# A change to a kernel

A Trainium2 kernel in raw Bass. Each change is traced through the code before it is run; then its result is given, and at the end why.

## The inputs

From the reference program:

~~~python
D_MODEL = 1024
BATCH = 1
SEQ = 1024
DEPTH = 1
GRID_W = 64
CTX_LEN = 256
D_MIX = D_MODEL
D_ATTN = D_MIX // 2
D_POOL = D_MIX - D_ATTN
MLA_HEADS = 4
QK_NOPE_DIM = 128
QK_ROPE_DIM = 64
QK_HEAD_DIM = QK_NOPE_DIM + QK_ROPE_DIM
V_HEAD_DIM = D_ATTN // MLA_HEADS
Q_LORA_RANK = 256
KV_LORA_RANK = 128
ROPE_AXIS_DIM = QK_ROPE_DIM // 2
ROPE_BASE = 10000.0
POOL_WINDOWS = (2, 4, 8, 16)
POOL_GROUPS = len(POOL_WINDOWS)
POOL_GROUP_DIM = D_POOL // POOL_GROUPS
Q_BLOCK = 128
NORM_EPS = 1e-6
OFF_CQ = 0
OFF_CKV = OFF_CQ + Q_LORA_RANK
OFF_KR = OFF_CKV + KV_LORA_RANK
OFF_GA = OFF_KR + QK_ROPE_DIM
OFF_PIN = OFF_GA + D_ATTN
OFF_GP = OFF_PIN + D_POOL
D_IN_PROJ = OFF_GP + D_POOL
DEPTH_2 = 2
N_EVEN = (DEPTH_2 + 1) // 2
N_ODD = DEPTH_2 // 2
CHUNK = 64
EPS = 1e-6
RET_HEADS = 4
RET_DV = D_MODEL // 2 // RET_HEADS
RET_DK = RET_DV
GLA_HEADS = 4
GLA_DV = D_MODEL // 2 // GLA_HEADS
GLA_DK = GLA_DV // 2
GLA_RANK = 16
GLA_TAU = 16.0
AB_IN = sum(AB_SIZES)
HGRN_DK = 128
def setup_inputs(seed=0):
    out = dict(first_inputs(seed))
    for name, value in second_inputs(seed + 1).items():
        if name != "x":
            out[name + "_2"] = value
    return out
def setup_inputs(seed=0):
    import zlib
    import numpy as np
    out = dict(_drawn_inputs(seed))
    spreads = {}
    factors = {'ctx': 6.634,
     'c_ctx': 3.5,
     'b_mod': 3.04,
     'q_lora_g': 8.0,
     'kv_lora_g': 6.098,
     'q_norm_g': 8.0,
     'k_norm_g': 8.0,
     'pool_scale': 2.733,
     'norm_mix_g_2': 2.807,
     'norm_ffn_g_2': 7.829,
     'final_norm_g_2': 8.098,
     'gla_b_a2_2': 3.723,
     'ret_norm_g_2': 21.721,
     'gla_norm_g_2': 8.0,
     'hgrn_lb_logits_2': 7.348,
     'hgrn_norm_g_2': 24.822}
    for name, (base, spread) in spreads.items():
        noise = np.random.default_rng([zlib.crc32(name.encode()), seed]).standard_normal(out[name].shape)
        drawn = base * np.exp(spread * noise) if base else spread * noise
        out[name] = __import__('jax').numpy.asarray(drawn.astype(out[name].dtype))
    for name, factor in factors.items():
        out[name] = (out[name] * factor).astype(out[name].dtype)
    return out
~~~

## The kernel

This version passes the check below. Parts that the changes do not touch are left out, as marked.

~~~python
import math
from contextlib import ExitStack, contextmanager
import numpy as np
import concourse.bass as bass
from concourse import mybir
P = 128
F32 = mybir.dt.float32
I32 = mybir.dt.int32
U32 = mybir.dt.uint32
ALU = mybir.AluOpType
ACT = mybir.ActivationFunctionType
AX = mybir.AxisListType
ds = bass.ds
D = 1024
T = 1024
CTX = 256
NT = T // P
# ... lines 18 to 21 left out
QK = NOPE + ROPE
# ... lines 23 to 25 left out
NK = KEYS // P
# ... lines 27 to 29 left out
NE = 8
E_FF = 3584
EF_T = E_FF // P
UNIT, BLOCKS = 288, 3
SPAN, PAIR, REST = BLOCKS * P, 2 * P, UNIT - 2 * P
WIDTHS = (192, 240, 248, 256, 264, 272, 288)
PER_EXPERT = -(-T // UNIT)
MAX_UNITS = (2 * T + NE * (UNIT - 1)) // UNIT
SLOTS = MAX_UNITS * SPAN
# ... lines 39 to 45 left out
def shape_constants():
# ... lines 47 to 51 left out
    row, col = np.repeat(np.arange(T // 64, dtype=f), 64), np.tile(np.arange(64, dtype=f), T // 64)
# ... lines 53 to 70 left out
def stage(nc, name, *sems):
    handles = [nc.alloc_semaphore(f"{name}_{s}") for s in sems]
# ... lines 73 to 79 left out
    def at(self, off, *shape):
        n = math.prod(shape)
        ap = self.t[:, off:off + n]
        if len(shape) == 2:
            return ap.rearrange("p (a b) -> p a b", a=shape[0])
        if len(shape) == 3:
            return ap.rearrange("p (a b c) -> p a b c", a=shape[0], b=shape[1])
        return ap
# ... lines 88 to 91 left out
def credit(eng, sem, n):
    eng.nop().then_inc(sem, n)
def norm_stage(nc, g, name, src, n, eps_d, dst, scale, shift=None, rows_out=None):
    ss, sq, rs = g.small.at(0, 16), g.small.at(16, 16), g.small.at(32, 16)
    junk, xs = g.scratch.at(0, D), g.scratch.at(D, 2, D)
# ... lines 97 to 150 left out
def project(nc, g, name, K, groups, w_src, nb, wbufs, evac, early=(), then=None, early_sem=0):
    early_by = [(b + early_sem, g.n_early[b + early_sem]) for b in early]
    G = len(groups)
    NB = 8
# ... lines 155 to 226 left out
def front_stage(nc, g, I):
    A = g.arena
# ... lines 229 to 250 left out
    ss, sq, rs = g.small.at(0, NK), g.small.at(10, NK), g.small.at(20, NK)
# ... lines 252 to 265 left out
        before = [min(FILL, n + n // 2) for n in (i, i + 1)]
# ... lines 267 to 271 left out
    with stage(nc, "front", *names) as (block, cvec, rest, x0, x1, x2, x3, x4, x5, x6, x7, x8, x9, m0, m1, m2, m3, m4, m5, m6, m7, m_gate, w_l, w_ga, w_gp, w_pin,
# ... lines 273 to 275 left out
        x_in, m_in, br_out = (x0, x1, x2, x3, x4, x5, x6, x7, x8, x9), (m0, m1, m2, m3, m4, m5, m6, m7), (br0, br1)
# ... lines 277 to 470 left out
        def _(dve):
# ... lines 472 to 598 left out
            for i, f in enumerate(F_ORDER):
# ... lines 600 to 602 left out
                cur, n, bufs, step = u, 1, (s2, s4), 0
                while n < width:
# ... lines 605 to 607 left out
                    cur, n, step = to, 2 * n, step + 1
# ... lines 609 to 618 left out
        def _(act):
# ... lines 620 to 629 left out
            def square(t):
                act.wait_ge(x_in[t], 16)
                if t >= 2:
                    act.wait_ge(x_tr, t - 1)
                nc.scalar.activation(xs[t % 2], tile_of(t), ACT.Square, accum_out=ss[:, t:t + 1])
                act.drain()
                nc.scalar.activation(sq[:, t:t + 1], ss[:, t:t + 1], ACT.Sqrt, scale=1.0 / D, bias=g.eps[:, 0:1]).then_inc(root, 1)
# ... lines 637 to 692 left out
def attention_stage(nc, g, I):
    A = g.arena
    scale = QK ** -0.5
# ... lines 696 to 702 left out
    ss, sq, rs = (g.small.at(16 + NT * i, NT) for i in range(3))
# ... lines 704 to 715 left out
    with stage(nc, "attn", *names) as (block, w_in, x_in, sc, halved, neg, exped, tr_done, ev_done, pv, o_done, bt_tr, bt_taken, co_done, co_taken, xadded, root, xs_made, n_tr, n_taken, n_st, ht_in):
# ... lines 717 to 865 left out
        def _(dve):
# ... lines 867 to 895 left out
            def residual(t, n):
                dve.wait_ge(co_done, 2 * t + n + 1)
                half, own = slice(n * 512, (n + 1) * 512), g.br[:, t, n * 512:(n + 1) * 512]
# ... lines 899 to 974 left out
def project_one_reader(nc, g, name, K, groups, w_src, nb, wbufs, evac, early=(), write_after=None):
    G, NB = len(groups), 8
# ... lines 977 to 1022 left out
def ffn_stage(nc, g, I, xt):
    A = g.arena
# ... lines 1025 to 1036 left out
    ss, sq, rs = (g.small.at(NT * i, NT) for i in range(3))
# ... lines 1038 to 1046 left out
    ORDER = (2, 4, 6, 5, 3, 1, 7)
    STEPS, NB = 4 * len(ORDER), 4
# ... lines 1049 to 1076 left out
    with stage(nc, "ffn", *names) as (block, w0, w1, mm, silu, hidden, s_made, t_made, pm, p1_made, g0_silu, g1_silu, taken, hid, x_low, x_high, b11, b21, b22, b12, b21_again, piece, piece_used, combined, summed, dn_done, xadded, root, xs_made, n_tr, n_taken):
# ... lines 1078 to 1140 left out
        def _(pe):
# ... lines 1142 to 1176 left out
            def down(n):
# ... lines 1178 to 1190 left out
                for k in range(K):
                    if n == 0 and k == K - 1:
                        pe.wait_ge(summed, LS_BY[n])
                    tokens = hidden_of(2, 2, t, k, k + 1) if m == 4 else hidden_of(1, 1, t, k, k + 1) if m == 3 else sum_of(n, k, k + 1)
# ... lines 1195 to 1233 left out
        def _(dve):
# ... lines 1235 to 1246 left out
            def take(i, b, then):
                def bank(j):
                    return g.ps[:, 4 * b + j, :]
                def row(half):
# ... lines 1251 to 1307 left out
            def add_piece(i, q, to):
                k0, k1 = PIECES[q]
                dve.wait_ge(piece, 16 * (3 * i + q + 1))
                own = low[q] if to is low else to[:, k0:k1, :]
# ... lines 1312 to 1403 left out
def mixer_zero_stage(nc, g, I):
    A = g.arena
    w = I["ab_w_in_2"].rearrange("a k n -> (a k) n")
    w_ab = I["ab_w_out_2"].rearrange("a k n -> (a k) n")
    F, H, L, HALF = 2, HEADS, NLEV - 1, P // 2
    S = L + 2
# ... lines 1410 to 1450 left out
    ss, sq, rs = g.small.at(8, 8), g.small.at(16, 8), g.small.at(24, 8)
    ss1, sq1, rs1 = g.small.at(32, 1), g.small.at(33, 1), g.small.at(34, 1)
    qdec, kdec, norm_r, norm_g, posc = g.small.at(40, H), g.small.at(44, H), g.small.at(48, 1), g.small.at(49, 1), g.small.at(56, NT)
    early = list(g.n_early)
# ... lines 1455 to 1493 left out
    with stage(nc, "m0", *names) as (block, consts, pos_in, w0, w1, wg0, wg1, wo0, wo1, mm, cleared, alone_taken, alone_out, firsts, taken, s_made, t_made, v_made, x_home, ba_taken, b_taken, zed, ln_made, la_made,
# ... lines 1495 to 1596 left out
        def _(pe):
# ... lines 1598 to 1630 left out
            def other_five(block, n, last_turns=None):
                t, wt = tiles_of[block][n], w_of[block]
                t1, t2, t4 = sums_of[block]
                own, far = slice(t * P, (t + 1) * P), slice((t + 4) * P, (t + 5) * P)
# ... lines 1635 to 1708 left out
            def gates(c, i):
                n, k0 = i // 2, i % 2 * 4
                if k0 == 0:
                    pe.wait_ge(wg_in[n], 16)
                    if c >= 2:
                        pe.wait_ge(xadded, 2 * (c - 2) + n + 1)
                for k in range(k0, k0 + 4):
                    last = nc.tensor.matmul(g.ps[:, 6 + n, :], ht[:, k, c * P:(c + 1) * P], wg[n][:, k, :], start=(k == 0), stop=(k == KD - 1))
                if k0:
                    last.then_inc(gg_done, 1)
# ... lines 1719 to 1849 left out
        def _(dve):
# ... lines 1851 to 1853 left out
            def token_sums(t):
                own = slice(t * P, (t + 1) * P)
# ... lines 1856 to 1862 left out
            def weight_sums(one, two, sums, whole_read=0):
                t1, t2, t4 = sums
                V.tensor_tensor(t1, two[:, 0:4, :], one[:, 0:4, :], ALU.subtract)
                dve.drain()
                V.tensor_tensor(t2, two[:, 4:8, :], t1, ALU.subtract)
                if whole_read:
                    dve.drain()
                    dve.wait_ge(mm, whole_read)
                V.tensor_tensor(two[:, 0:4, :], two[:, 4:8, :], two[:, 0:4, :], ALU.subtract).then_inc(t_made, 1)
                dve.drain()
                V.tensor_tensor(t4, one[:, 4:8, :], t2, ALU.subtract).then_inc(t_made, 1)
# ... lines 1874 to 2067 left out
            def update(c):
# ... lines 2069 to 2078 left out
                for f in range(F):
                    for u in range(2):
                        half, own = slice(64 * u, 64 * u + 64), slice(u * P, (u + 1) * P)
# ... lines 2082 to 2342 left out
    A = g.arena
# ... lines 2344 to 2352 left out
def project_scalar(nc, g, name, K, groups, w_src, wbuf, evac, early=None):
# ... lines 2354 to 2382 left out
def mixer_one_stage(nc, g, I):
    A = g.arena
    w = I["c_w_in_2"].rearrange("a k n -> (a k) n")
    w_c = I["c_w_out_2"].rearrange("a k n -> (a k) n")
    F, H, L, HALF = KD, KD, NLEV - 1, P // 2
    S = L + 2
# ... lines 2389 to 2419 left out
    ss, sq, rs = g.small.at(24, H), g.small.at(32, H), g.small.at(40, H)
# ... lines 2421 to 2425 left out
    early = list(g.n_early)
# ... lines 2427 to 2452 left out
    with stage(nc, "m1", *names) as (block, const_in, ht_out, wg0, wg1, w0, w1, wc0, wc1, wq0, wq1, wq2, wq3, s_made, t_made, pm, p1_made, taken, mm, bound, bounds, ln1, y_made, f_taken, ln2, lf_made,
# ... lines 2454 to 2459 left out
        q_in, v_in, h_in, x_in, x_stored = (q_in0, q_in1), (v_in0, v_in1), (h_in0, h_in1), (x_in0, x_in1), (x_st0, x_st1)
# ... lines 2461 to 2548 left out
        def _(pe):
# ... lines 2550 to 2577 left out
            def gates(c, i):
                n, k0 = i // 2, i % 2 * 4
                if k0 == 0:
                    pe.wait_ge(h_in[c % 2], 16 * (c // 2 + 1))
                    pe.wait_ge(wg_in[n], 16)
                    if c >= 2:
                        pe.wait_ge(xadded, 2 * (c - 2) + n + 1)
                for k in range(k0, k0 + 4):
                    last = nc.tensor.matmul(g.ps[:, 6 + n, :], hc[c % 2][:, k, :], wg[n][:, k, :], start=(k == 0), stop=(k == KD - 1))
                if k0:
                    last.then_inc(gg_done, 1)
# ... lines 2589 to 2690 left out
            def other_five(n, t):
                own, far = slice(t * P, (t + 1) * P), slice((t + 4) * P, (t + 5) * P)
# ... lines 2693 to 2759 left out
        def _(dve):
# ... lines 2761 to 2819 left out
            def normed(t):
# ... lines 2821 to 2823 left out
                for a in range(2):
                    half = slice(a * 512, (a + 1) * 512)
                    dve.wait_ge(squared, 2 * t + a + 1)
                    V.tensor_tensor(og[:, half], g.ps[:, 4 + a, :], gate[t % 2][:, half], ALU.mult)
                dve.wait_ge(root, t + 1)
# ... lines 2829 to 2831 left out
                V.tensor_tensor(by_head, by_head, rs.unsqueeze(2).broadcast_to([P, H, P]), ALU.mult).then_inc(og_made, 1)
            def residual(t, n):
                dve.wait_ge(co_done, 2 * t + n + 1)
                dve.wait_ge(x_in[t % 2], 16 * (t // 2 + 1))
# ... lines 2836 to 2855 left out
            def weights_a(n):
                gate, rise = gate_of(n), rise_of(n)
                if n < 4:
                    for b in range(2):
                        dve.wait_ge(g.early[b], early[b])
# ... lines 2861 to 2899 left out
            V.tensor_tensor(wr, wr, g.ffn_g[:, 8:16].unsqueeze(2).broadcast_to([P, KD, 32]), ALU.mult).then_inc(wr_made, 1)
# ... lines 2901 to 3065 left out
        def _(act):
# ... lines 3067 to 3084 left out
            def squares(t):
# ... lines 3086 to 3088 left out
                for h in range(H):
                    last = nc.scalar.activation(ht3[:, h, :], g.ps[:, 4 + h // 4, (h % 4) * P:(h % 4 + 1) * P], ACT.Square, accum_out=ss[:, h:h + 1])
                    if h % 4 == 3:
                        last.then_inc(squared, 1)
# ... lines 3093 to 3099 left out
            def root_x():
                nc.scalar.activation(sq3, ss3, ACT.Sqrt, scale=1.0 / D, bias=g.eps[:, 0:1]).then_inc(root3, 1)
# ... lines 3102 to 3114 left out
            nc.scalar.activation(lc, lb_, ACT.Ln, bias=1.0).then_inc(bound, 1)
# ... lines 3116 to 3121 left out
            def forgets(m):
# ... lines 3123 to 3138 left out
                if m:
                    nc.scalar.activation(u2, u2, ACT.Ln, bias=1.0).then_inc(ln2, 1)
                if m < F:
                    nc.scalar.activation(u1, u1, ACT.Ln, bias=1.0).then_inc(ln1, 1)
# ... lines 3143 to 3171 left out
            for c in range(NT + 2):
# ... lines 3173 to 3181 left out
                if before:
                    act.drain()
                    nc.scalar.activation(sq, ss, ACT.Sqrt, scale=1.0 / P, bias=g.eps_q[:, 0:1]).then_inc(root, 1)
# ... lines 3185 to 3195 left out
                if before:
# ... lines 3197 to 3199 left out
                    nc.scalar.activation(ot, g.ps[:, 4:6, :].rearrange("p a (f n) -> p (a f) n", n=P), ACT.Copy, scale=norm_col).then_inc(ot_ready, 1)
# ... lines 3201 to 3228 left out
    A = g.arena
# ... lines 3230 to 3233 left out
ROUTE = ("iota", "consts", "steps", "tokens", "topped", "exped", "weighed", "counted", "cols", "ids_made", "tabled", "listed")
def router(nc, g, S, sems):
    iotas, consts, steps, tokens, topped, exped, weighed, counted, cols_made, ids, tabled, listed = sems
    SL = BLOCKS * (MAX_UNITS + 1)
    C = 2 * NT
# ... lines 3239 to 3241 left out
    upto, rank, slot_e, picked_e = S.at(400, NE, NT), S.at(464, NE, NT), S.at(528, NE, NT), S.at(592, C, NE)
    posf, col, block, w12 = S.at(720, C), S.at(736, C), S.at(752, C), S.at(768, NT, 2)
    Q, J, M = PER_EXPERT * NE, len(WIDTHS), PER_EXPERT - 1
    cc, lev, key, place, rev, e_of = (S.at(784 + 32 * i, Q) for i in range(6))
    iu, eidx, iota8, tok = S.at(976, MAX_UNITS), S.at(992, MAX_UNITS), S.at(1008, NE), S.at(1016, NT)
    least, wider, more, start_at = S.at(1024, J), S.at(1032, J), S.at(1048, M, NE), S.at(1072, M)
    past, ahead, row = S.at(1080, J, Q), S.at(1304, Q, Q), S.at(1304, MAX_UNITS, Q)
    over, slot_1, moved = S.at(2328, M, NE, NT), S.at(2520, NE, NT), S.at(2584, NE, NT)
    iota_col, iota_block = S.at(2648, P), S.at(2776, SL)
    tok_block, in_col = S.at(2832, C, SL), S.at(3600, C, P)
    def on_gpsimd(pool):
# ... lines 3253 to 3264 left out
        nc.gpsimd.iota(e_of, [[0, PER_EXPERT], [1, NE]], base=0, channel_multiplier=0, allow_small_or_imprecise_dtypes=True)
        pool.drain().then_inc(steps, 1)
        nc.gpsimd.iota(iota_block, [[1, SL]], base=0, channel_multiplier=0, allow_small_or_imprecise_dtypes=True)
        nc.gpsimd.iota(iota_col, [[1, P]], base=0, channel_multiplier=0, allow_small_or_imprecise_dtypes=True)
        nc.gpsimd.iota(tok, [[P, NT]], base=0, channel_multiplier=1, allow_small_or_imprecise_dtypes=True)
        nc.gpsimd.iota(iu, [[1, MAX_UNITS]], base=0, channel_multiplier=0, allow_small_or_imprecise_dtypes=True)
        pool.drain().then_inc(tokens, 1)
    def on_tensor(pe):
        pe.wait_ge(consts, 1)
        pe.wait_ge(topped, 1)
# ... lines 3275 to 3280 stand in the diff
        last.then_inc(ids, 1)
    def on_scalar(act):
        act.wait_ge(exped, 1)
        nc.scalar.activation(w12[:, :, 1], w12[:, :, 0], ACT.Exp).then_inc(weighed, 1)
    def on_vector(dve):
        v = nc.vector
        def step(x):
            x
            dve.drain()
# ... lines 3290 to 3301 left out
        step(last)
        step(v.tensor_scalar(cc, cc, float(UNIT), None, ALU.min))
        dve.wait_ge(steps, 1)
        step(v.tensor_tensor(past, cc.unsqueeze(1).broadcast_to([P, J, Q]), least.unsqueeze(2).broadcast_to([P, J, Q]), ALU.is_gt))
        v.tensor_reduce(lev, past.rearrange("p j q -> p q j"), AX.X, ALU.add)
        step(v.tensor_tensor(rank.rearrange("p e t -> p (e t)"), upto.rearrange("p e t -> p (e t)"), g.ps[:, 2, 0:NT * NE], ALU.add))
        v.scalar_tensor_tensor(key, lev, float(Q), rev, ALU.mult, ALU.add)
        for j in range(M):
            last = v.tensor_scalar(over[:, j], rank, start_at[:, j:j + 1], None, ALU.is_gt)
# ... lines 3311 to 3316 stand in the diff
        for j in range(M):
            v.tensor_tensor(moved, over[:, j], more[:, j].unsqueeze(2).broadcast_to([P, NE, NT]), ALU.mult)
            dve.drain()
            step(v.tensor_tensor(slot_1 if j + 1 < M else slot_e, slot_1, moved, ALU.add))
        for a in range(2):
# ... lines 3322 to 3328 stand in the diff
        step(v.scalar_tensor_tensor(col, block, -float(P), posf, ALU.mult, ALU.add))
        for j in range(C):
# ... lines 3331 to 3350 stand in the diff
    HEAD = STEPS - TAIL
    xg = A.at(0, BLOCKS, D)
    xt = A.at(3072, KD, UNIT)
    hid = A.at(5376, EF_T, UNIT)
    s1, s2, s3, s4 = (A.at(13440 + STEPS * P * i, STEPS, P) for i in range(4))
    wup = [A.at(20608 + 4096 * i, KD, 512) for i in range(2)]
    wraw = [A.at(28800 + 2048 * i, 2, D) for i in range(RAW)]
    sums = [[A.at(39040 + 2048 * i + 512 * j, 512) for j in range(4)] for i in range(SUMS)]
    sg = A.at(45184, 2, UNIT)
# ... lines 3360 to 3367 stand in the diff
    posf, apart, in_last, w = (g.small.at(24 + 16 * i, 2 * NT) for i in range(4))
    limit, by_last = g.small.at(88, 1), g.small.at(96, NT, 2)
    w_last, slot_last = by_last[:, :, 0], by_last[:, :, 1]
    wg_v = I["moe_w_gate_2"].rearrange("a e (k p) n -> p (a e) k n", p=P)
    wu_v = I["moe_w_up_2"].rearrange("a e (k p) n -> p (a e) k n", p=P)
    wd_v = I["moe_w_down_2"].rearrange("a e (f p) n -> p (a e) f n", p=P)
# ... lines 3374 to 3387 stand in the diff
        def last_unit(eng):
            eng.wait_ge(tabled, 1)
            return eng.value_load(g.upto[0:1, J:J + 1], min_val=2 * T // UNIT - 1, max_val=MAX_UNITS - 1)
        def landed(eng, u, i):
            r = i % RAW
            eng.wait_ge(raw_in[r], u * (16 * loads_of[r]) + (16 * (i // RAW) + 16))
        @block.sync
        def _(sp):
            sp.dma_start(grow, rows(I["final_norm_g_2"])).then_inc(g.x_back, 16)
            def weights(u, e):
                def load_up(i):
                    b = i % 2
                    sp.wait_ge(up_done, u * EF_T + (2 * i + 1))
                    for a, w in enumerate((wg_v, wu_v)):
                        sp.dma_start(wup[b][:, :, a * 256:(a + 1) * 256], w[:, ds(e, 1), :, ds(i * 256, 256)].rearrange("p e k n -> p (e k) n")).then_inc(up_in[b], 16)
                def load_down(i):
                    sp.wait_ge(step_done, u * STEPS + (max(i - RAW + 1, 0) + 1))
                    sp.dma_start(wraw[i % RAW], wd_v[:, ds(e, 1), 2 * i:2 * i + 2, :].rearrange("p e k n -> p (e k) n")).then_inc(raw_in[i % RAW], 16)
                for i in range(NB_UP):
                    load_up(i)
                    if 4 <= i < 4 + RAW:
                        load_down(i - 4)
                for i in range(RAW, STEPS):
                    load_down(i)
            sp.wait_ge(tabled, 1)
            weights(0, sp.value_load(g.table[0:1, 0, 0:1], min_val=0, max_val=NE - 1))
# ... lines 3414 to 3423 stand in the diff
                nc.gpsimd.indirect_dma_start(xg[:, b, :], None, g.h_dram, bass.IndirectOffsetOnAxis(ap=list_of[:, b:b + 1], axis=0),
                                             bounds_check=T - 1, oob_is_err=False).then_inc(xgot[b], 16)
            def fetch(u):
                nc.gpsimd.tensor_copy(idx, g.ids[:, ds(u * BLOCKS, BLOCKS)])
                pool.drain()
                for b in range(BLOCKS):
                    gather(b, idx)
                for b in range(BLOCKS):
                    pool.wait_ge(xgot[b], u * 16 + 16)
            route_pool(pool)
            pool.wait_ge(listed, 1)
# ... lines 3435 to 3444 stand in the diff
            pool.wait_ge(places, 1)
            pool.dma_start(g.last_dram.rearrange("(t p) c -> p t c", p=P), by_last).then_inc(listed_last, 16)
            pool.wait_ge(listed_last, 16)
            for b in range(2):
# ... lines 3449 to 3466 stand in the diff
                pool.wait_ge(z_ready, n_done + 1)
                nc.gpsimd.indirect_dma_start(out[0], bass.IndirectOffsetOnAxis(ap=g.to_row[:, b:b + 1], axis=0), yb[:, b, :], None,
                                             bounds_check=T - 1, oob_is_err=False).then_inc(over, 16)
            pool.wait_ge(over, 32)
        @block.vector
        def _(dve):
            V = nc.vector
            route_dve(dve)
            end = last_unit(dve)
            def take_x(u, b):
                n = P if b < 2 else REST
                banks = g.ps[:, 2 * (b % 2):2 * (b % 2) + 2, :].rearrange("p a (k t) -> p (a k) t", t=P)[:, :, 0:n]
                dve.wait_ge(x_turned, u * BLOCKS + (b + BLOCKS + 1))
                V.tensor_tensor(xt[:, :, b * P:b * P + n], banks, g.ffn_g[:, 8:16].unsqueeze(2).broadcast_to([P, KD, n]), ALU.mult).then_inc(xt_ready, 1)
# ... lines 3481 to 3485 left out
            last.then_inc(zeroed, 1)
# ... lines 3487 to 3503 left out
            dve.drain().then_inc(places, 1)
# ... lines 3505 to 3514 left out
            def ups(u, first, end):
                with dve.Fori(first, end) as i:
                    for b in range(2):
                        dve.wait_ge(silu, u * EF_T + i * 2 + (b + 1))
                        V.tensor_tensor(hid[:, ds(i * 2 + b, 1), :].rearrange("p a t -> p (a t)"), sg[:, b, :], g.ps[:, 2 * b + 1, 0:UNIT], ALU.mult).then_inc(hidden, 1)
                    token_sums(u, i)
            def weight_sums(u, i):
                b11, b12, b21, b22 = (wraw[i % RAW][:, k, n * 512:(n + 1) * 512] for k, n in ((0, 0), (0, 1), (1, 0), (1, 1)))
                t1, t2, t3, t4 = sums[i % SUMS]
                dve.drain()
                landed(dve, u, i)
                dve.wait_ge(step_done, u * STEPS + (max(i - SUMS + 1, 0) + 1))
                V.tensor_tensor(t1, b12, b11, ALU.subtract)
                V.tensor_tensor(t3, b22, b12, ALU.subtract)
                dve.drain()
# ... lines 3530 to 3543 stand in the diff
                low, high = yb[:, 0, :], yb[:, 1, :]
                dve.drain()
                dve.wait_ge(y_out, u * 48 + 16)
                dve.wait_ge(p1_made, u + 1)
                product(u, 2)
                V.tensor_tensor(low[:, 0:512], p1, g.ps[:, B2, :], ALU.add).then_inc(taken, 1)
                product(u, 3)
                V.tensor_tensor(low[:, 512:D], p1, g.ps[:, B6, :], ALU.add).then_inc(taken, 1)
                dve.drain()
                product(u, 4)
                V.tensor_tensor(high[:, 0:512], low[:, 512:D], g.ps[:, B7, :], ALU.add).then_inc(taken, 1)
                take_x(u + 1, 0)
                dve.drain()
                product(u, 5)
                V.tensor_tensor(high[:, 512:D], high[:, 0:512], g.ps[:, B5, :], ALU.add)
                V.tensor_tensor(low[:, 512:D], low[:, 512:D], g.ps[:, B5, :], ALU.add).then_inc(taken, 1)
                take_x(u + 1, 1)
                dve.drain()
                product(u, 6)
                V.tensor_tensor(high[:, 0:512], high[:, 0:512], g.ps[:, B4, :], ALU.add).then_inc(taken, 1)
                dve.drain().then_inc(y_high, 1)
                take_x(u + 1, 2)
                dve.drain()
                product(u, 7)
                V.tensor_tensor(low[:, 512:D], low[:, 512:D], g.ps[:, B3, :], ALU.add).then_inc(taken, 1)
                dve.drain().then_inc(y_low, 1)
            def own_rows():
                dve.wait_ge(slot_numbers, 1)
                dve.wait_ge(told, 32)
                V.tensor_scalar(halves, n_slot, limit, 0.5, ALU.add, ALU.add)
                V.tensor_copy(own_f, g.own)
                dve.drain()
                V.tensor_tensor(fits, halves, from_row[:, :, 1], ALU.is_equal)
                V.tensor_scalar(own_f, own_f, -float(T), None, ALU.add)
                dve.drain()
                V.tensor_tensor(own_f, own_f, fits, ALU.mult)
                dve.drain()
                V.tensor_scalar(own_f, own_f, float(T), None, ALU.add)
                dve.drain()
# ... lines 3583 to 3592 stand in the diff
                dve.drain()
                dve.wait_ge(y_out, u * 48 + 16)
                dve.wait_ge(p1_made, u + 1)
                product(u, 2)
# ... lines 3597 to 3607 stand in the diff
                product(u, 5)
                V.tensor_tensor(high[:, 512:D], high[:, 0:512], g.ps[:, B5, :], ALU.add)
                V.tensor_tensor(low[:, 512:D], low[:, 512:D], g.ps[:, B5, :], ALU.add).then_inc(taken, 1)
                dve.drain()
                V.scalar_tensor_tensor(high[:, 512:D], high[:, 512:D], w[1], xr[:, 1, 512:D], ALU.mult, ALU.add).then_inc(z_made, 1)
                V.scalar_tensor_tensor(high[:, 0:512], high[:, 0:512], w[1], xr[:, 1, 0:512], ALU.mult, ALU.add)
                V.scalar_tensor_tensor(low[:, 512:D], low[:, 512:D], w[0], xr[:, 0, 512:D], ALU.mult, ALU.add)
                dve.drain()
                product(u, 6)
                V.scalar_tensor_tensor(high[:, 0:512], g.ps[:, B4, :], w[1], high[:, 0:512], ALU.mult, ALU.add).then_inc(taken, 1)
                dve.drain().then_inc(z_made, 1)
                product(u, 7)
                V.scalar_tensor_tensor(low[:, 512:D], g.ps[:, B3, :], w[0], low[:, 512:D], ALU.mult, ALU.add).then_inc(taken, 1)
                dve.drain().then_inc(z_made, 1)
                for n_done, b in enumerate((1, 0)):
                    dve.wait_ge(z_root, n_done + 1)
                    V.reciprocal(rs[:, NT + b:NT + b + 1], sq[:, NT + b:NT + b + 1])
# ... lines 3625 to 3663 stand in the diff
                        nc.scalar.activation(sg[:, b, :], g.ps[:, 2 * b, 0:UNIT], ACT.Silu).then_inc(silu, 1)
            def first_product(u):
                act.wait_ge(p_done, u * 7 + 1)
                nc.scalar.activation(p1, g.ps[:, B1, :], ACT.Copy).then_inc(p1_made, 1)
            with act.Fori(0, end) as u:
                gates(u)
                by_unit = g.y_dram[0:SLOTS, :].rearrange("(u b p) d -> p u b d", b=BLOCKS, p=P)
                first_product(u)
                act.wait_ge(rest_done, u + 1)
                act.wait_ge(y_out, u * 48 + 16)
                nc.scalar.activation(ye, g.ps[:, B_REST, 0:256], ACT.Copy).then_inc(rest_made, 1)
                act.wait_ge(rest_made, u + 1)
                act.dma_start(by_unit[0:REST, ds(u, 1), 2, :].rearrange("p u (c n) -> c p (u n)", c=4), ye).then_inc(y_out, 16)
                act.wait_ge(y_high, u + 1)
# ... lines 3678 to 3697 stand in the diff
            act.drain()
            square(yb[:, 1, 512:D], NT + 1)
            act.drain()
            for b in (1, 0):
                nc.scalar.activation(ss[:, NT + b:NT + b + 1], ss[:, NT + b:NT + b + 1], ACT.Identity, scale=1.0 / D, bias=g.eps[:, 0:1])
            act.drain()
            for n_done, b in enumerate((1, 0)):
                act.wait_ge(z_made, n_done + 3)
                square(yb[:, b, 512 * (1 - b):512 * (2 - b)], NT + 2 + b)
                act.drain()
# ... lines 3708 to 3717 stand in the diff
                pe.wait_ge(xgot[b], u * 16 + 16)
                if b == 2:
                    pe.wait_ge(xt_ready, u * BLOCKS + 1)
                for k in range(KD):
                    last = nc.tensor.transpose(g.ps[:, 2 * (b % 2) + k // 4, (k % 4) * P:(k % 4 + 1) * P], xg[:, b, k * P:(k + 1) * P], g.ident)
                last.then_inc(x_turned, 1 + skipped)
            def up(u, N):
                with pe.Fori(0, NB_UP // 2) as i:
                    pe.wait_ge(xt_ready, u * BLOCKS + BLOCKS)
                    for b in range(2):
                        pe.wait_ge(up_in[b], u * (NB_UP // 2 * 32) + i * 32 + 32)
                        for f in range(2):
                            pe.wait_ge(hidden, u * EF_T + i * 4 + (2 * b + f + 1))
# ... lines 3731 to 3735 left out
                            last.then_inc(up_done, 1)
# ... lines 3737 to 3749 left out
            def down(u, N, nb):
                pe.wait_ge(zeroed, 1)
                pe.wait_ge(s_made, u * STEPS + (STEPS - 1))
                for i in range(HEAD):
                    pe.wait_ge(t_made, u * STEPS + (i + 1))
                    for bank in (B5, B4, B3, B1, B2, B6, B7):
                        if i == 0 and bank == B1:
                            pe.wait_ge(hidden, u * EF_T + (EF_T + 2))
# ... lines 3758 to 3761 left out
                pe.wait_ge(s_made, u * STEPS + STEPS)
                for i in range(HEAD, STEPS):
                    landed(pe, u, i)
                if N > PAIR:
                    for i in range(HEAD, STEPS):
                        last = rest_of(i)
                    last.then_inc(rest_done, 1)
                else:
                    credit(pe, rest_done, 1)
                for bank in (B1, B2, B6, B7, B5, B4, B3):
                    if bank == B6:
                        pe.wait_ge(t_made, u * STEPS + STEPS)
# ... lines 3774 to 3790 left out
            def of_width(j):
                first = upto[j + 1] if j + 1 < len(WIDTHS) else 0
# ... lines 3793 to 3810 left out
    A = g.arena
# ... lines 3812 to 3816 left out
    A = g.arena
# ... lines 3818 to 3830 left out
def program(nc, I, out):
    with ExitStack() as cx:
# ... lines 3833 to 3835 left out
        arena = sb("arena", 49600)
        g.arena = Arena(arena)
        psum = cx.enter_context(nc.psum_tensor("psum", [P, 8, 512], F32))
        g.ps = psum
# ... lines 3840 to 3842 left out
        g.eps = sb("eps", 1)
# ... lines 3844 to 3849 left out
        g.gate_row = sb("gate_row", D)[:, :]
        g.axial = sb("axial", 2, NT, ROPE)[:, :, :, :]
# ... lines 3852 to 3856 left out
        g.early, g.n_early = [nc.alloc_semaphore(f"early{b}") for b in range(2)], [0, 0]
        g.moved = [nc.alloc_semaphore("moved_x_out")]
# ... lines 3859 to 3861 left out
        g.pos, g.gk = sb("pos", NT, 2, dt=U32)[:, :, :], sb("gk", NT, 2)[:, :, :]
        g.pos_last = sb("pos_last", NT, dt=U32)[:, :]
        g.top, g.top_i = sb("top", NT, 8)[:, :, :], sb("top_i", NT, 8, dt=U32)[:, :, :]
        g.ids, g.idx = sb("ids", BLOCKS * (MAX_UNITS + 1), dt=U32)[:, :], sb("idx", BLOCKS, dt=U32)[:, :]
        g.own, g.to_row = sb("own", 2, dt=U32)[:, :], sb("to_row", 2, dt=U32)[:, :]
        g.table, g.upto = sb("table", 1, MAX_UNITS, dt=I32)[:, :, :], sb("upto", len(WIDTHS) + 1, dt=I32)[:, :]
        g.zeros = sb("zeros", ZERO_W)[:, :]
        g.y_cleared = nc.alloc_semaphore("y_cleared")
        g.x_back = nc.alloc_semaphore("x_back")
        g.x_away = nc.alloc_semaphore("x_away")
        g.x_sent = nc.alloc_semaphore("x_sent")
        g.x_dram = nc.dram_tensor("x_dram", (T, D), F32).ap()
# ... lines 3874 to 3879 left out
        g.y_dram = nc.dram_tensor("y_dram", (SLOTS + 1, D), F32).ap()
# ... lines 3881 to 3888 left out
    arrays, I = {}, {}
# ... lines 3890 to 3892 left out
        I[name] = nc.dram_tensor(f"in_{name}", a.shape, mybir.dt.from_np(a.dtype), kind="ExternalInput").ap()
# ... lines 3894 to 3896 left out
~~~

## The check

Each version is built for the chip and then run in the instruction-level simulator with its race detector on. The run must end, and the outputs must be finite and agree with the reference within bounds. A version can fail by a data race, a semaphore race, a deadlock, NaN or inf, wrong values, a read of memory that it has not written, or a refusal by the build. The simulator fills memory that was never written with NaN and refuses most reads of bytes that still belong to an earlier tile.

## Change 1, to the kernel above

~~~diff
--- before.py
+++ after.py
@@ -3275,6 +3275,7 @@
         by_expert = mask.rearrange("p t e -> p e t")
         nc.tensor.matmul(g.ps[:, 1, 0:NT * NE], g.ones, by_expert, start=True, stop=True)
         nc.tensor.matmul(g.ps[:, 2, 0:NT * NE], exclusive, by_expert, start=True, stop=True).then_inc(counted, 1)
+    def list_on_tensor(pe):
         for j in range(C):
             pe.wait_ge(cols_made, j + 1)
             last = nc.tensor.matmul(g.ps[:, 3, 0:SL], in_col[:, j, :], tok_block[:, j, :], start=(j == 0), stop=(j == C - 1))
@@ -3311,6 +3312,14 @@
         step(last)
         step(v.tensor_tensor(ahead, key.unsqueeze(1).broadcast_to([P, Q, Q]), key.unsqueeze(2).broadcast_to([P, Q, Q]), ALU.is_gt))
         step(v.tensor_reduce(place, ahead, AX.X, ALU.add))
+        dve.wait_ge(tokens, 1)
+        step(v.tensor_tensor(row, place.unsqueeze(1).broadcast_to([P, MAX_UNITS, Q]), iu.unsqueeze(2).broadcast_to([P, MAX_UNITS, Q]), ALU.is_equal))
+        v.tensor_reduce(wider[:, 0:J], past, AX.X, ALU.add)
+        step(v.tensor_tensor(row, row, e_of.unsqueeze(1).broadcast_to([P, MAX_UNITS, Q]), ALU.mult))
+        step(v.tensor_reduce(eidx, row, AX.X, ALU.add))
+        step(v.tensor_copy(g.table[:, 0, :], eidx))
+        v.tensor_copy(g.upto[:, 0:J], wider[:, 0:J])
+        step(v.tensor_scalar(g.upto[:, J:J + 1], wider[:, 0:1], -1.0, None, ALU.add).then_inc(tabled, 1))
         step(v.tensor_tensor(more, place[:, NE:Q].rearrange("p (j e) -> p j e", e=NE), place[:, 0:Q - NE].rearrange("p (j e) -> p j e", e=NE), ALU.subtract))
         v.scalar_tensor_tensor(slot_1, place[:, 0:NE].unsqueeze(2).broadcast_to([P, NE, NT]), float(SPAN), rank, ALU.mult, ALU.add)
         step(v.tensor_scalar(more, more, float(SPAN), -float(UNIT), ALU.mult, ALU.add))
@@ -3322,7 +3331,6 @@
             v.tensor_tensor(picked_e.rearrange("p (t a) e -> p t a e", a=2)[:, :, a, :], slot_e.rearrange("p e t -> p t e"), onehot[:, :, a, :], ALU.mult)
         dve.drain()
         step(v.tensor_reduce(posf, picked_e, AX.X, ALU.add))
-        dve.wait_ge(tokens, 1)
         step(v.tensor_scalar(block, posf, 1.0 / P, 0.5 / P - 0.5, ALU.mult, ALU.add))
         step(v.tensor_scalar(block, block, MAGIC, None, ALU.add))
         step(v.tensor_scalar(block, block, MAGIC, None, ALU.subtract))
@@ -3331,20 +3339,13 @@
             v.tensor_scalar(tok_block[:, j, :], iota_block, block[:, j:j + 1], tok[:, j // 2:j // 2 + 1], ALU.is_equal, ALU.mult)
             v.tensor_scalar(in_col[:, j, :], iota_col, col[:, j:j + 1], None, ALU.is_equal).then_inc(cols_made, 1)
         v.tensor_copy(g.pos.rearrange("p t a -> p (t a)"), posf)
-        step(v.tensor_tensor(row, place.unsqueeze(1).broadcast_to([P, MAX_UNITS, Q]), iu.unsqueeze(2).broadcast_to([P, MAX_UNITS, Q]), ALU.is_equal))
-        v.tensor_reduce(wider[:, 0:J], past, AX.X, ALU.add)
-        step(v.tensor_tensor(row, row, e_of.unsqueeze(1).broadcast_to([P, MAX_UNITS, Q]), ALU.mult))
-        step(v.tensor_reduce(eidx, row, AX.X, ALU.add))
-        step(v.tensor_copy(g.table[:, 0, :], eidx))
-        v.tensor_copy(g.upto[:, 0:J], wider[:, 0:J])
-        step(v.tensor_scalar(g.upto[:, J:J + 1], wider[:, 0:1], -1.0, None, ALU.add).then_inc(tabled, 1))
+        dve.wait_ge(ids, 1)
+        v.tensor_copy(g.ids, g.ps[:, 3, 0:SL]).then_inc(listed, 1)
         dve.wait_ge(weighed, 1)
         step(v.tensor_scalar(w12[:, :, 0], w12[:, :, 1], 1.0, None, ALU.add))
         step(v.reciprocal(g.gk[:, :, 0], w12[:, :, 0]))
         v.tensor_tensor(g.gk[:, :, 1], g.gk[:, :, 0], w12[:, :, 1], ALU.mult)
-        dve.wait_ge(ids, 1)
-        v.tensor_copy(g.ids, g.ps[:, 3, 0:SL]).then_inc(listed, 1)
-    return on_gpsimd, on_tensor, on_scalar, on_vector
+    return on_gpsimd, (on_tensor, list_on_tensor), on_scalar, on_vector
 def expert_stage(nc, g, I, A, x, grow, out):
     NB_UP, STEPS, TAIL = E_FF // 256, E_FF // 256, 3
     RAW, SUMS = 5, 3
@@ -3360,8 +3361,8 @@
     yb, ye, p1 = A.at(45760, 2, D), A.at(47808, 256), A.at(48064, 512)
     idx = g.idx
     J = len(WIDTHS)
-    ring, junk = [A.at(3072, D), A.at(4096, D), g.gate_row, g.axial.rearrange("p a t r -> p (a t r)")], A.at(45184, 512)
-    xr = A.at(28800 + 2048 * (RAW - 1), 2, D)
+    ring, junk = [yb[:, 0, :], yb[:, 1, :], g.gate_row, g.axial.rearrange("p a t r -> p (a t r)")], A.at(45184, 512)
+    xr, square_of = xg[:, 0:2, :], A.at(3072, D)
     ss, sq, rs = g.small.at(0, NT + 4), g.small.at(112, NT + 2), g.small.at(12, NT + 2)
     n_slot, from_row, own_f, fits = g.small.at(122, 2), g.small.at(124, 2, 2), g.small.at(128, 2), g.small.at(130, 2)
     halves = g.small.at(132, 2)
@@ -3374,14 +3375,14 @@
     loads_of = [len(range(r, STEPS, RAW)) for r in range(RAW)]
     B1, B2, B6, B7, B5, B4, B3, B_REST = range(8)
     names = (*ROUTE, "xg0", "xg1", "xg2", "u0", "u1", *(f"raw{r}" for r in range(RAW)), "xt_tr", "xt", "up", "sg", "hid", "s_made", "t_made", "step", "p_done", "p1_made", "taken",
-             "rest_done", "rest_made", "y_low", "y_high", "yout", "zero", "places", "begin", "x_home", "ye0", "ye1", "ye2", "ye3", "added", "slot_numbers", "listed_last", "own_ids", "told", "row_made", "xr_free", *(f"x_kept{t}" for t in range(NT)), "root", "ready", "out", "xr_in", "z", "z_root", "z_ready", "over")
+             "rest_done", "rest_made", "y_low", "y_high", "yout", "zero", "places", "begin", "ye0", "ye1", "ye2", "ye3", "added", "slot_numbers", "listed_last", "own_ids", "told", "row_made", "x_free", "x_in0", "x_in1", "x_in2", "x_kept", "squared", "x_whole", "root", "ready", "out", "xr_in", "z", "z_root", "z_ready", "over")
     with stage(nc, "moe", *names) as (block, *handles):
         route, (xg0, xg1, xg2, u0, u1, raw0, raw1, raw2, raw3, raw4, x_turned, xt_ready, up_done, silu, hidden, s_made, t_made, step_done, p_done, p1_made, taken,
-                rest_done, rest_made, y_low, y_high, y_out, zeroed, places, begin, x_home, ye0, ye1, ye2, ye3, added, slot_numbers, listed_last, own_ids, told, row_made, xr_free, xk0, xk1, xk2, xk3, xk4, xk5, xk6, xk7, root, ready, stored, xr_in, z_made, z_root, z_ready, over) = handles[:len(ROUTE)], handles[len(ROUTE):]
+                rest_done, rest_made, y_low, y_high, y_out, zeroed, places, begin, ye0, ye1, ye2, ye3, added, slot_numbers, listed_last, own_ids, told, row_made, x_free, xi0, xi1, xi2, x_kept, squared, x_whole, root, ready, stored, xr_in, z_made, z_root, z_ready, over) = handles[:len(ROUTE)], handles[len(ROUTE):]
         up_in, raw_in, xgot = (u0, u1), (raw0, raw1, raw2, raw3, raw4), (xg0, xg1, xg2)
         tabled, listed = route[-2:]
         route_pool, route_pe, route_act, route_dve = router(nc, g, Arena_at(A, 5376), route)
-        early_in, x_kept = (ye0, ye1, ye2, ye3), (xk0, xk1, xk2, xk3, xk4, xk5, xk6, xk7)
+        early_in, x_in = (ye0, ye1, ye2, ye3), (xi0, xi1, xi2)
         def units(eng):
             eng.wait_ge(tabled, 1)
             return eng.value_load(g.upto[0:1, 0:1], min_val=2 * T // UNIT, max_val=MAX_UNITS)
@@ -3414,10 +3415,6 @@
             n = units(sp)
             with sp.Fori(1, n) as u:
                 weights(u, sp.value_load(g.table[0:1, 0, ds(u, 1)], min_val=0, max_val=NE - 1))
-            for t in range(NT):
-                sp.wait_ge(ready, t + 1)
-                sp.dma_start(out[0, t * P:(t + 1) * P, :], x[:, t]).then_inc(stored, 16)
-            sp.wait_ge(stored, 16 * NT)
         @block.gpsimd
         def _(pool):
             def gather(b, list_of):
@@ -3435,10 +3432,10 @@
             for b in range(BLOCKS):
                 gather(b, g.ids)
             n = units(pool)
-            with pool.Fori(1, n + 1) as u:
+            end = last_unit(pool)
+            with pool.Fori(1, end + 1) as u:
                 pool.wait_ge(x_turned, u * BLOCKS + BLOCKS)
                 fetch(u)
-            end = last_unit(pool)
             nc.gpsimd.tensor_copy(g.own, g.ids[:, ds(end * BLOCKS, 2)])
             nc.gpsimd.iota(n_slot, [[P, 2]], base=0, channel_multiplier=1, allow_small_or_imprecise_dtypes=True)
             pool.drain().then_inc(slot_numbers, 1)
@@ -3449,18 +3446,35 @@
                 nc.gpsimd.indirect_dma_start(from_row[:, b, :], None, g.last_dram, bass.IndirectOffsetOnAxis(ap=g.own[:, b:b + 1], axis=0),
                                              bounds_check=T - 1, oob_is_err=False).then_inc(told, 16)
             pool.wait_ge(begin, 1)
-            pool.dma_start(x, g.x_dram.rearrange("(t p) d -> p t d", p=P)).then_inc(x_home, 16)
-            for i in range(2 * NT):
-                if i >= 4:
-                    pool.wait_ge(added, i - 3)
-                nc.gpsimd.indirect_dma_start(ring[i % 4], None, g.y_dram, bass.IndirectOffsetOnAxis(ap=g.pos[:, i // 2, i % 2:i % 2 + 1], axis=0),
-                                             bounds_check=SLOTS, oob_is_err=False).then_inc(early_in[i % 4], 16)
+            def begin_tile(t):
+                if t >= 3:
+                    pool.wait_ge(x_kept, 16 * (t - 2))
+                    pool.wait_ge(squared, t - 2)
+                pool.dma_start(xg[:, t % 3, :], g.x_dram[t * P:(t + 1) * P, :]).then_inc(x_in[t % 3], 16)
+                for a in range(2):
+                    i = 2 * t + a
+                    if i >= 4:
+                        pool.wait_ge(added, i - 3)
+                    nc.gpsimd.indirect_dma_start(ring[i % 4], None, g.y_dram, bass.IndirectOffsetOnAxis(ap=g.pos[:, t, a:a + 1], axis=0),
+                                                 bounds_check=SLOTS, oob_is_err=False).then_inc(early_in[i % 4], 16)
+            def keep_tile(t):
+                pool.wait_ge(added, 2 * t + 2)
+                pool.dma_start(g.x_dram[t * P:(t + 1) * P, :], xg[:, t % 3, :]).then_inc(x_kept, 16)
+                pool.wait_ge(x_kept, 16 * (t + 1))
+            begin_tile(0)
             for t in range(NT):
-                pool.wait_ge(x_kept[t], 16)
-            pool.wait_ge(xr_free, 1)
+                if t + 1 < NT:
+                    begin_tile(t + 1)
+                keep_tile(t)
+            pool.wait_ge(squared, NT)
             for b in range(2):
                 nc.gpsimd.indirect_dma_start(xr[:, b, :], None, g.x_dram, bass.IndirectOffsetOnAxis(ap=g.own[:, b:b + 1], axis=0),
                                              bounds_check=T - 1, oob_is_err=False).then_inc(xr_in, 16)
+            pool.wait_ge(xr_in, 32)
+            for b in range(BLOCKS):
+                credit(pool, xgot[b], 16)
+            pool.wait_ge(x_free, 1)
+            pool.dma_start(x, g.x_dram.rearrange("(t p) d -> p t d", p=P)).then_inc(x_whole, 16)
             pool.wait_ge(row_made, 1)
             pool.wait_ge(stored, 16 * NT)
             for n_done, b in enumerate((1, 0)):
@@ -3530,14 +3544,12 @@
                 V.tensor_tensor(t2, b22, t1, ALU.subtract)
                 dve.drain()
                 V.tensor_tensor(t4, b21, t2, ALU.subtract).then_inc(t_made, 1)
-            def early(i):
-                t, a = i // 2, i % 2
-                dve.wait_ge(early_in[i % 4], 16 * (i // 4 + 1))
-                if i == 0:
-                    dve.wait_ge(g.x_back, 16)
-                    dve.wait_ge(x_home, 16)
-                dve.drain()
-                V.scalar_tensor_tensor(x[:, t], ring[i % 4], g.gk[:, t, a:a + 1], x[:, t], ALU.mult, ALU.add).then_inc(added, 1)
+            def early(t):
+                dve.wait_ge(x_in[t % 3], 16 * (t // 3 + 1))
+                for i in (2 * t, 2 * t + 1):
+                    dve.wait_ge(early_in[i % 4], 16 * (i // 4 + 1))
+                    dve.drain()
+                    V.scalar_tensor_tensor(xg[:, t % 3, :], ring[i % 4], g.gk[:, t, i % 2:i % 2 + 1], xg[:, t % 3, :], ALU.mult, ALU.add).then_inc(added, 1)
             def product(u, n):
                 dve.wait_ge(p_done, u * 7 + n)
             def results(u):
@@ -3583,10 +3595,6 @@
                 V.tensor_copy(g.to_row, own_f)
                 dve.drain().then_inc(row_made, 1)
             def scale(t):
-                dve.wait_ge(root, t + 1)
-                V.reciprocal(rs[:, t:t + 1], sq[:, t:t + 1])
-                dve.wait_ge(x_kept[t], 16)
-                dve.drain()
                 V.scalar_tensor_tensor(x[:, t], x[:, t], rs[:, t:t + 1], grow, ALU.mult, ALU.mult).then_inc(ready, 1)
             def last_results(u):
                 low, high, w = yb[:, 0, :], yb[:, 1, :], [from_row[:, b, 0:1] for b in range(2)]
@@ -3597,11 +3605,9 @@
                 V.tensor_tensor(low[:, 0:512], p1, g.ps[:, B2, :], ALU.add).then_inc(taken, 1)
                 product(u, 3)
                 V.tensor_tensor(low[:, 512:D], p1, g.ps[:, B6, :], ALU.add).then_inc(taken, 1)
-                scale(6)
                 dve.drain()
                 product(u, 4)
                 V.tensor_tensor(high[:, 0:512], low[:, 512:D], g.ps[:, B7, :], ALU.add).then_inc(taken, 1)
-                scale(7)
                 dve.wait_ge(xr_in, 32)
                 dve.drain()
                 V.scalar_tensor_tensor(low[:, 0:512], low[:, 0:512], w[0], xr[:, 0, 0:512], ALU.mult, ALU.add).then_inc(z_made, 1)
@@ -3625,39 +3631,48 @@
                     dve.drain()
                     V.scalar_tensor_tensor(yb[:, b, :], yb[:, b, :], rs[:, NT + b:NT + b + 1], grow, ALU.mult, ALU.mult)
                     dve.drain().then_inc(z_ready, 1)
-            def unit(u, last=False):
+            def unit(u):
                 ups(u, 0, 10)
                 for i in range(SUMS):
                     weight_sums(u, i)
                 ups(u, 10, NB_UP)
-                if last:
-                    dve.wait_ge(y_out, u * 48 + 16)
-                    credit(dve, begin, 1)
-                    own_rows()
                 for i in range(SUMS, STEPS):
                     weight_sums(u, i)
-                    if last and i == STEPS - 2:
-                        credit(dve, xr_free, 1)
-                    if last and 5 <= i < 5 + NT:
-                        early(2 * (i - 5))
-                        early(2 * (i - 5) + 1)
-                    if last and 8 <= i:
-                        scale(i - 8)
-                if last:
-                    last_results(u)
-                else:
-                    results(u)
+                results(u)
+            def last_one(u):
+                dve.wait_ge(y_out, u * 48 + 16)
+                credit(dve, begin, 1)
+                ups(u, 0, 2)
+                own_rows()
+                for t in range(NT):
+                    early(t)
+                    ups(u, t + 2, t + 3)
+                for i in range(SUMS):
+                    weight_sums(u, i)
+                ups(u, 10, NB_UP)
+                credit(dve, x_free, 1)
+                dve.wait_ge(root, 1)
+                V.reciprocal(rs[:, 0:NT], sq[:, 0:NT])
+                dve.drain()
+                for i in range(SUMS, STEPS):
+                    weight_sums(u, i)
+                    if i == 5:
+                        dve.wait_ge(g.x_back, 16)
+                        dve.wait_ge(x_whole, 16)
+                    if 5 <= i < 5 + NT:
+                        scale(i - 5)
+                last_results(u)
             with dve.Fori(0, end) as u:
                 unit(u)
-            unit(end, last=True)
+            last_one(end)
         @block.scalar
         def _(act):
             route_act(act)
             end = last_unit(act)
             credit(act, y_out, 16)
             act.wait_ge(g.y_cleared, 32)
-            def gates(u):
-                with act.Fori(0, EF_T // 2) as i:
+            def gates(u, first=0, end=EF_T // 2):
+                with act.Fori(first, end) as i:
                     for b in range(2):
                         act.wait_ge(up_done, u * EF_T + i * 2 + (b + 4))
                         act.wait_ge(hidden, u * EF_T + i * 2 + (b + 1))
@@ -3678,20 +3693,18 @@
                 act.dma_start(by_unit[:, ds(u, 1), 1, :].rearrange("p u d -> p (u d)"), yb[:, 1, :]).then_inc(y_out, 16)
                 act.wait_ge(y_low, u + 1)
                 act.dma_start(by_unit[:, ds(u, 1), 0, :].rearrange("p u d -> p (u d)"), yb[:, 0, :]).then_inc(y_out, 16)
-            gates(end)
             def square(v, n):
                 nc.scalar.activation(junk, v, ACT.Square, accum_out=ss[:, n:n + 1])
-            def root_of(v, n, m, sem):
-                square(v[:, 0:512], n)
+            for t in range(NT):
+                gates(end, 2 * (t > 0) + t - (t > 0), t + 2)
+                act.wait_ge(added, 2 * t + 2)
+                nc.scalar.activation(square_of, xg[:, t % 3, :], ACT.Square, accum_out=ss[:, t:t + 1]).then_inc(squared, 1)
                 act.drain()
-                nc.scalar.activation(ss[:, n:n + 1], ss[:, n:n + 1], ACT.Identity, scale=1.0 / D, bias=g.eps[:, 0:1])
-                square(v[:, 512:D], NT + 3)
-                act.drain()
-                nc.scalar.activation(sq[:, m:m + 1], ss[:, NT + 3:NT + 4], ACT.Sqrt, scale=1.0 / D, bias=ss[:, n:n + 1]).then_inc(sem, 1)
+            gates(end, NT + 1)
+            nc.scalar.activation(sq[:, 0:NT], ss[:, 0:NT], ACT.Sqrt, scale=1.0 / D, bias=g.eps[:, 0:1]).then_inc(root, 1)
             for t in range(NT):
-                act.wait_ge(added, 2 * t + 2)
-                act.dma_start(g.x_dram[t * P:(t + 1) * P, :], x[:, t]).then_inc(x_kept[t], 16)
-                root_of(x[:, t], t, t, root)
+                act.wait_ge(ready, t + 1)
+                act.dma_start(out[0, t * P:(t + 1) * P, :], x[:, t]).then_inc(stored, 16)
             first_product(end)
             act.wait_ge(z_made, 2)
             square(yb[:, 0, 0:512], NT)
@@ -3708,10 +3721,11 @@
                 nc.scalar.activation(sq[:, NT + b:NT + b + 1], ss[:, NT + 2 + b:NT + 3 + b], ACT.Sqrt, scale=1.0 / D, bias=ss[:, NT + b:NT + b + 1]).then_inc(z_root, 1)
         @block.tensor
         def _(pe):
-            route_pe(pe)
+            credit(pe, up_done, 3)
+            route_pe[0](pe)
             pe.wait_ge(tabled, 1)
             upto = [pe.value_load(g.upto[0:1, j:j + 1], min_val=0, max_val=MAX_UNITS) for j in range(len(WIDTHS))]
-            credit(pe, up_done, 3)
+            route_pe[1](pe)
             credit(pe, step_done, 1)
             credit(pe, x_turned, BLOCKS)
             def turn_x(u, b, skipped=0):
~~~

### Trace

1. The diff in order.
 - Router, tensor side: `on_tensor` is split; `list_on_tensor` keeps the bank 3 matmuls that wait on `cols_made`.
 - Router, vector side: `wait_ge(tokens, 1)` and the `row`, `eidx`, `g.table`, `g.upto` block with `tabled` move up; the `g.ids` copy with `listed` moves before `weighed`; the tensor entry of the return becomes a pair.
 - Expert buffers: `ring[0:2]` becomes the two `yb` rows, `xr` becomes `xg[:, 0:2, :]`, new `square_of = A.at(3072, D)`.
 - Semaphores: `x_home`, `xr_free` and the per-tile `x_kept` go; `x_free`, `x_in0..2`, one `x_kept`, `squared`, `x_whole` come.
 - SP: the stores to `out` leave, and ACT takes them.
 - Pool: the fetch loop ends at `end`; tiles of x pass through `xg[:, t % 3]`; `xgot` gets a credit of 16; x is reloaded after `x_free`.
 - DVE: `early(t)` adds into `xg`; `scale` loses its waits; `last_one` interleaves `early` with `ups`.
 - ACT: `gates` takes a range, squares come between gates, one batched root.
 - PE: `up_done` credit moves first; `route_pe[0]` and `[1]` surround the `upto` loads.

2. Router move. `row` and `ahead` both start at 1304. Does `row` overwrite `ahead` too soon? `step(v.tensor_reduce(place, ahead, ...))` drains before `row` is written. `iu` is produced before `tokens`, which is now waited just above; `e_of` is produced before `steps`, already waited. `past` and `place` are complete. `wider[:, 0:J]` is made before two further drained steps, then copied. Every operand has a writer, so the move holds.

3. PE split. Bank 3 is written by `list_on_tensor`, then read by the `g.ids` copy, then written by `turn_x`. `turn_x` waits `xgot`, pool gathers only after `listed`, and `listed` sits on that copy. `cols_made` comes after `tabled` on DVE, and PE waits `tabled` first, so no cycle. The credit of 3 on `up_done` ahead of routing lets SP pass `up_done >= 1`, but SP still waits `tabled` before its first weight; router scratch starts at 5376 and its last printed item ends at 5376 + 3600 + 2048 = 11024, below `wup` at 20608.

4. The shortened fetch. Old fetches ran one past the last unit. Counts per `xgot[b]`: 16 for unit 0, then 16 for each of u = 1..end, giving 16(end+1). The new credit gives 16(end+2), which is what `turn_x(end + 1, b)` asks, `u * 16 + 16`. The credit follows `xr_in >= 32`; `xg[:, 2]` holds a finished x tile. Every byte that PE would turn has been written, and the DMA increments were waited before the credit. Counts agree.

5. Does `begin_tile(0)` overwrite `xg` while unit `end` is still being turned? Pool waits `begin`, credited by DVE in `last_one`, after `results(end - 1)` ran `take_x(end, 2)`, which waits `x_turned >= (end - 1) * 3 + 6 + ...`, the third turn of unit `end`. `end` is at least 6, so `results` did run. The write is ordered.

6. `yb` as ring: `last_one` waits `y_out >= end * 48 + 16`, so the three stores of each earlier unit have landed before `begin`. The last use of ring 0 and 1 is in `early(7)` at the latest; `last_results` writes `low` later on the same engine, after drains. Safe.

7. Tile pipeline by hand. t = 0: x in slot 0, ring 0 and 1. t = 1: slot 1, ring 2 and 3. t = 2: slot 2, ring 0 after `added >= 1`. t = 3: slot 0 after `x_kept >= 16` and `squared >= 1`. t = 7: slot 1 after `x_kept >= 80` and `squared >= 5`. `x_in[t % 3]` targets are 16, 32, 48. ACT ranges: t = 0 gives 0..2, t = 1 gives 2..3, t = 7 gives 8..9, then 9..14. DVE gives 0..2, then `ups(t + 2, t + 3)` up to 9..10, then 10..14. ACT does square 0 before gate 2 and DVE does `early(0)` before `ups(2, 3)`; no cycle appears.

8. x reload: `x_free` follows all `ups`, whose `silu` waits cover every up matmul, so even if x lies over `wup` the reads are finished. `scale(0)` at i = 5 waits `x_back` and `x_whole`; `root` covers all eight sums. ACT stores wait `ready`.

9. `square_of = A.at(3072, D)` covers words 3072 to 4096. Who else holds these? `xt = A.at(3072, KD, UNIT)` covers 3072 to 3072 + 8 * 288 = 5376. So `square_of` is xt for k = 0, 1, 2 and the first 160 columns of k = 3. The old code also used 3072 (for `ring`), but its gathers came after `begin`, credited after `ups(10, NB_UP)`, when the last unit's up products were finished.
 Is xt dead at the first square now? ACT runs `gates(end, 0, 2)`, tiles 0 to 3, waits `added >= 2`, then writes `square_of`. The gates prove only `up_done` for tiles 0 to 3 of 28. `up` waits `xt_ready` in each trip and makes the remaining 24 tiles from this xt; the matmul operand lines are left out, but `take_x` fills xt for exactly this consumer, and no other copy of the turned tokens is printed.

10. Is the ACT write ordered against PE's reads? PE gates each tile on `hidden >= u * EF_T + i * 4 + (2 * b + f + 1)`; with the two-bank alternation (`sg[:, b]`, banks 2b) tile 4 needs tile 2's product and tile 5 needs tile 3's. DVE issues both in `ups(0, 2)`, before `own_rows` and `early(0)`. So PE may read xt for tiles 4 and 5 while ACT's square 0 waits only for `added >= 2`. No semaphore from tile 4 or 5 reaches ACT before the square: the gate for them, `up_done`, comes after it in ACT's stream. The two accesses are unordered.
 The exact initial credit of `hidden` is in a left-out line. If it let PE run no further ahead, tile 4 would still be read after the overwrite, with squares of x in place of tokens.

11. Later tiles. Tiles 6 and 7 follow `hidden` of 4 and 5, which follow square 0 through `silu`; these reads are ordered and take x squared as token data for k = 0 to 3. The last unit's hidden rows are then wrong, and its rows enter `last_results`. So a wrong-value fault lies behind the race as well.

12. Weighing: router, fetch count, `yb` ring, tile pipeline and reload close. The open fault is ACT's square over live xt beside PE's up matmuls. It is present in program order on every schedule, and the race detector should report it before outputs are compared; wrong values would be the second form. Forecast: a data race in SBUF on xt.

Verdict before the run: it fails with a data race (chance of passing: 4 in 100).

### Result

The version failed with a data race.

~~~text
RaceCondition: Single-core race (core 0)
WRITE(arena) without proper synchronization with prior op READ(arena) which is PE instruction #10360, but this WRITE is only synchronized with PE instructions through #10335.
Prior Instruction I-19002 :  PE Matmult out=[dt.float32@psum_set+1536:[[4096, 128], [1, 256]]] in=[dt.float32@arena_set+3072:[[49600, 128], [1, 256]], dt.float32@arena_set+20992:[[49600, 128], [1, 128]]] start_tensor_calc=True stop_tensor_calc=False tile_size=(128, 128) tile_position=(0, 0) 
Current Instruction I-16639 : ACT Activation wait:S[moe_added]>=2 out=[dt.float32@arena_set+3072:[[49600, 128], [1, 1024]], dt.float32@small_set:[[136, 128], [1, 1]]] in=[dt.float32@arena_set:[[49600, 128], [1, 1024]], 0, 1, 0] func=ActivationFunctionType.Square  update:S[moe_squared]++1
~~~

## Trying a fix

Steps 9 and 10 found it: ACT's Square, released by moe_added>=2, writes arena_set+3072 while PE Matmult #10360 reads it; ACT is synchronized only through #10335. Repair needs 1024 words outside xt, idle during all eight squares; the last weight-sum buffer, 43136 to 44160, supplies them.

~~~diff
--- before.py
+++ after.py
@@ -3363,5 +3363,5 @@
     J = len(WIDTHS)
     ring, junk = [yb[:, 0, :], yb[:, 1, :], g.gate_row, g.axial.rearrange("p a t r -> p (a t r)")], A.at(45184, 512)
-    xr, square_of = xg[:, 0:2, :], A.at(3072, D)
+    xr, square_of = xg[:, 0:2, :], A.at(39040 + 2048 * (SUMS - 1), D)
     ss, sq, rs = g.small.at(0, NT + 4), g.small.at(112, NT + 2), g.small.at(12, NT + 2)
     n_slot, from_row, own_f, fits = g.small.at(122, 2), g.small.at(124, 2, 2), g.small.at(128, 2), g.small.at(130, 2)
~~~

Before `added` moves, DVE has passed `product(end - 1, 7)`, likely PE's last read of these sums. DVE rewrites them only after `ups(9, 10)`, whose twentieth `silu` of the unit follows square 7 and its drain on ACT. The xt race closes and no space is added. The risk is a left-out user of the sums, or a later fault, such as the turn after the last unit, that this race hid; both seem small. Chance of passing: 84 in 100.

The patched version stopped with an error in the simulator.

~~~text
RuntimeError: Attempt to update semaphore #121 moe_xg0 but it's being used by a software dma
~~~

### A second try, on top of the first

The data race of the first try is no longer reported; the simulator now stops on a fault that it hid. The message says that moe_xg0, `xgot[0]`, was updated while a software DMA uses it. The change's `credit(pool, xgot[b], 16)` adds to it with a `nop`, but Pool's gathers in `gather(b, list_of)` increment it. The same slip covers `xgot[1]` and `xgot[2]`. Step 4 counted rightly: the shortened fetch leaves 16 * (end + 1), and `turn_x` of unit end + 1 wants 16 more. A repair can supply these through DMAs. The two `xr` gathers can increment `xgot[0]` and `xgot[1]`; one gather into the idle third block serves `xgot[2]`. Pool and DVE then wait for the gathers at end * 16 + 32. A repeated fetch of blocks 0 and 1 would collide with `xr`.

~~~diff
--- before.py
+++ after.py
@@ -3470,8 +3470,8 @@
             for b in range(2):
                 nc.gpsimd.indirect_dma_start(xr[:, b, :], None, g.x_dram, bass.IndirectOffsetOnAxis(ap=g.own[:, b:b + 1], axis=0),
-                                             bounds_check=T - 1, oob_is_err=False).then_inc(xr_in, 16)
-            pool.wait_ge(xr_in, 32)
+                                             bounds_check=T - 1, oob_is_err=False).then_inc(xgot[b], 16)
+            gather(2, idx)
             for b in range(BLOCKS):
-                credit(pool, xgot[b], 16)
+                pool.wait_ge(xgot[b], end * 16 + 32)
             pool.wait_ge(x_free, 1)
             pool.dma_start(x, g.x_dram.rearrange("(t p) d -> p t d", p=P)).then_inc(x_whole, 16)
@@ -3609,5 +3609,6 @@
                 product(u, 4)
                 V.tensor_tensor(high[:, 0:512], low[:, 512:D], g.ps[:, B7, :], ALU.add).then_inc(taken, 1)
-                dve.wait_ge(xr_in, 32)
+                for b in range(2):
+                    dve.wait_ge(xgot[b], u * 16 + 32)
                 dve.drain()
                 V.scalar_tensor_tensor(low[:, 0:512], low[:, 0:512], w[0], xr[:, 0, 0:512], ALU.mult, ALU.add).then_inc(z_made, 1)
~~~

Every increment of `xgot` now comes from a Pool DMA, each issued after Pool waited for the earlier ones, so the counts reach end * 16 + 32 without a race. Block 2 is idle after `squared` and `x_kept`, and `idx` still holds unit end's list. PE and DVE only read `xr` afterwards. The risk is a left-out turn in PE's order, or a later fault that has not shown yet. Chance of passing: 77 in 100.

The patched version passed the check.

The pass confirms that the patches together clear both reported faults; the first alone ran and stopped at the second fault, no run tested the second alone, and the patched version was not run on a chip. They cure them: squares miss xt, and Pool DMAs count `xgot`. The change stays. The second patch adds one gather, which the reload of x now follows, and leaves `xr_in` unused. That product 7 ends PE's reads of the sums rests partly on left-out lines, as the first forecast said with "likely". That PE still turns the blocks of unit end + 1, for which the extra counts are needed, rests on left-out lines too.

## Why change 1 failed

The deciding rule is from the code: a buffer still to be read may not take other output. Before the change, words from 3072 were reused only after `begin`, which followed `ups(10, NB_UP)` and so every up product of the last unit.

The second rule is the check's: a semaphore that software DMAs are using takes no increment from a `nop` or a compute instruction. The old loop, up to `n`, kept it by fetching once past the last unit.

For the first fault a chip would be harmed: the Trainium skill's overview says engines run in parallel unless a semaphore orders them, and tiles 4 and 5 could read squares, as tiles from 6 onward would. For the second fault no run shows what a chip would do; the skill's DMA page asks that a semaphore for DMA be dedicated to it.

The trace in hindsight. The forecast was right about the first fault. Steps 9 and 10 decided it.

Step 4 has the right count, but it passed the credit by which the count was reached: a `nop` may not add to `xgot`, which software DMAs use. Step 12 therefore closed the fetch count too early. The race hid this fault until the squares had moved.

Step 2 is false in "two further drained steps": three stand between, for `row`, `eidx` and `g.table`. Step 5 leaves its count unfinished in "(end - 1) * 3 + 6 + ...": `take_x(end, 2)` waits for `end * 3 + 6`. Neither alters the finding.

Step 10 left the credit of `hidden` open, but `u * EF_T + (EF_T + 2)` in `down` implies 2, so tile 5 does follow tile 3's product. Step 9 inferred the matmul operand, whose lines are left out; the message shows it.

Step 11's "these reads are ordered" holds for square 0 only: tiles 6 and 7 follow square 0, but square 1 waits only for tiles 4 and 5 and `added >= 4`, so it is unordered with their reads.

The wrong values of step 11 were never seen in a run, since the check stopped at the race. The patched version lacks them, because its squares leave xt alone.

To carry over. When work such as squaring is moved from after a phase to between its trips, compare the word range of each scratch output with the operands that the remaining trips still read, and find the semaphore that covers the last of those reads. When a DMA is dropped and its count is made up elsewhere, check also what kind of instruction may update that semaphore.
